# A change to a kernel

A Trainium2 kernel in Tile for eight cores. Each change is traced through the code before it is run; then its result is given, and at the end why.

## The inputs

From the reference program:

~~~python
D_MODEL = 1024
BATCH = 1
SEQ = 256
DEPTH = 2
D_RNN = D_MODEL
RG_HEADS = 4
RG_BLOCK = D_RNN // RG_HEADS
RG_CONV_WIDTH = 4
RG_C = 8.0
D_CONV = D_MODEL
CONV_KERNEL = 31
D_FF = D_MODEL * 7 // 2
N_EXPERTS = 8
TOP_K = 2
D_FF_EXPERT = D_MODEL * 7 // 2
RMS_EPS = 1e-6
LN_EPS = 1e-5
kernel_name = "hybrid_rglru_conformer_moe_trunk"
_drawn_inputs = setup_float32
def setup_float32(seed: int = 0) -> dict:
    key = jax.random.key(0)
    ks = jax.random.split(key, 32)
    f32 = jnp.float32
    n_even = (DEPTH + 1) // 2
    n_odd = DEPTH // 2
    def nrm(k, shape, fan_in):
        return jax.random.normal(k, shape, f32) * (fan_in ** -0.5)
    def small(k, shape, scale=0.02):
        return jax.random.normal(k, shape, f32) * scale
    u = jax.random.uniform(ks[11], (n_even, D_RNN), f32, minval=0.9, maxval=0.999)
    rec_lambda = jnp.log(u) - jnp.log1p(-u)
    return {
        "x": jax.random.normal(ks[0], (BATCH, SEQ, D_MODEL), f32),
        "norm_mix": 1.0 + small(ks[1], (DEPTH, D_MODEL)),
        "norm_ffn": 1.0 + small(ks[2], (DEPTH, D_MODEL)),
        "norm_out": 1.0 + small(ks[3], (D_MODEL,)),
        "rec_w_in": nrm(ks[4], (n_even, D_MODEL, 2 * D_RNN), D_MODEL),
        "rec_conv_w": nrm(ks[5], (n_even, RG_CONV_WIDTH, D_RNN), RG_CONV_WIDTH),
        "rec_conv_b": small(ks[6], (n_even, D_RNN)),
        "rec_gate_a_w": nrm(ks[7], (n_even, RG_HEADS, RG_BLOCK, RG_BLOCK), RG_BLOCK),
        "rec_gate_a_b": small(ks[8], (n_even, RG_HEADS, RG_BLOCK)),
        "rec_gate_x_w": nrm(ks[9], (n_even, RG_HEADS, RG_BLOCK, RG_BLOCK), RG_BLOCK),
        "rec_gate_x_b": small(ks[10], (n_even, RG_HEADS, RG_BLOCK)),
        "rec_lambda": rec_lambda,
        "rec_w_out": nrm(ks[12], (n_even, D_RNN, D_MODEL), D_RNN),
        "ffn_w_gate_up": nrm(ks[13], (n_even, D_MODEL, 2 * D_FF), D_MODEL),
        "ffn_w_down": nrm(ks[14], (n_even, D_FF, D_MODEL), D_FF),
        "cnv_w_pw1": nrm(ks[15], (n_odd, D_MODEL, 2 * D_CONV), D_MODEL),
        "cnv_b_pw1": small(ks[16], (n_odd, 2 * D_CONV)),
        "cnv_dw_w": nrm(ks[17], (n_odd, CONV_KERNEL, D_CONV), CONV_KERNEL),
        "cnv_dw_b": small(ks[18], (n_odd, D_CONV)),
        "cnv_ln_g": 1.0 + small(ks[19], (n_odd, D_CONV)),
        "cnv_ln_b": small(ks[20], (n_odd, D_CONV)),
        "cnv_w_pw2": nrm(ks[21], (n_odd, D_CONV, D_MODEL), D_CONV),
        "cnv_b_pw2": small(ks[22], (n_odd, D_MODEL)),
        "moe_router": nrm(ks[23], (n_odd, D_MODEL, N_EXPERTS), D_MODEL),
        "moe_w_gate_up": nrm(ks[24], (n_odd, N_EXPERTS, D_MODEL, 2 * D_FF_EXPERT), D_MODEL),
        "moe_w_down": nrm(ks[25], (n_odd, N_EXPERTS, D_FF_EXPERT, D_MODEL), D_FF_EXPERT),
    }
def setup_float32(seed=0):
    import zlib
    import numpy as np
    out = dict(_drawn_inputs(seed))
    spreads = {}
    factors = {'norm_out': 27.07,
     'rec_gate_a_b': 8.0,
     'rec_gate_x_b': 8.0,
     'cnv_ln_b': 2.967,
     'cnv_b_pw1': 3.46,
     'cnv_dw_b': 2.718,
     'cnv_ln_g': 2.818}
    for name, (base, spread) in spreads.items():
        noise = np.random.default_rng([zlib.crc32(name.encode()), seed]).standard_normal(out[name].shape)
        drawn = base * np.exp(spread * noise) if base else spread * noise
        out[name] = __import__('jax').numpy.asarray(drawn.astype(out[name].dtype))
    for name, factor in factors.items():
        out[name] = (out[name] * factor).astype(out[name].dtype)
    return out
def setup_inputs():
    return {k: jnp.asarray(v).astype(jnp.bfloat16) for k, v in setup_float32(0).items()}
~~~

## The kernel

This version passes the check below. Parts that the changes do not touch are left out, as marked.

~~~python
import concourse.bass as bass
import concourse.tile as tile
from concourse import mybir, masks
BF = mybir.dt.bfloat16
FH = mybir.dt.float16
F32 = mybir.dt.float32
U32 = mybir.dt.uint32
I32 = mybir.dt.int32
A = mybir.AluOpType
ACT = mybir.ActivationFunctionType
ET = mybir.EngineType
PSUM = bass.MemoryType.PSUM
# ... lines 13 to 15 left out
P = 128
T = 256
CAP = 128
CAPS = (80, 96, 112, 128)
FE = 3584
RMS_EPS = 1e-6
LN_EPS = 1e-5
def input_shard_spec():
    return {
# ... lines 25 to 28 left out
        "rec_conv_w": (None, None, HEAD),
        "rec_conv_b": (None, HEAD),
        "rec_lambda": (None, EIGHT),
        "rec_w_out": (None, None, EIGHT),
        "ffn_w_down": (None, EIGHT, None),
        "cnv_dw_w": (None, None, EIGHT),
        "cnv_dw_b": (None, EIGHT),
# ... lines 36 to 38 left out
def kernel(tc, ins, outs):
    with tc.manual_schedule(engines={ET.PE, ET.DVE, ET.Activation, ET.Pool, ET.SP}):
        body(tc, ins, outs)
def body(tc, ins, outs):
    nc = tc.nc
    out = outs[0]
    V, G, S, PE, SP = nc.vector, nc.gpsimd, nc.scalar, nc.tensor, nc.sync
# ... lines 46 to 50 left out
    def exchange_stats(dst, src, sdst, ssrc):
        with tc.collective(replica_groups=GROUPS, shared_outs=[dst, sdst], sems=2) as cc:
            r0, r1 = cc.sems
            i0 = cc.remote_dma_broadcast_einops(dst, src, remote_sem=r0, repeat="R p f -> S p R f")
            i1 = cc.remote_dma_broadcast_einops(sdst, ssrc(), remote_sem=r1, repeat="R p f -> S p R f")
            cc.wait_inc(r0, i0, acquire=[dst])
            cc.wait_inc(r1, i1, acquire=[sdst])
    def load(out, in_, after=None):
        d = SP.dma_start(out=out, in_=in_)
        if after is not None:
            tc.add_manual_dep(d.ins, after.ins.name, mybir.DependencyInfo(mybir.DependencyClass.Sync, mybir.DependencyReason.DATA), reason="pace")
        return d
    with (
        tc.tile_pool(name="persist", bufs=1) as pool,
        tc.tile_pool(name="work", bufs=1) as work,
        tc.tile_pool(name="region", bufs=1) as region,
        tc.tile_pool(name="psum", bufs=1, space=PSUM) as psum,
    ):
        def ps(tag, dt=F32, n=512):
            return psum.tile([P, n], dt, name="ps_" + tag, tag=tag)
        def at(offset, shape, dt, name):
            return region.tile(shape, dt, name=name, tag=name, offset=offset)
        def slot(tag, shape, dt, name):
            return work.tile(shape, dt, name=name, tag=tag)
        xs = slot("slot0", [P, 2, 1024], BF, "xs")
        for k in range(2):
# ... lines 77 to 91 stand in the diff
        wy = at(4096, [P, 8, P], BF, "wy")
        load(wy[:], w_in[:, :, bass.ds(pid * P, P)])
        gw = at(22528, [P, 2, 2, P], BF, "gw")
        for g, nm in enumerate(("rec_gate_a_w", "rec_gate_x_w")):
            load(gw[:, g], ins[nm][0, 0].rearrange("(k p) n -> p k n", p=P))
        xo = at(23552, [P, 2, P], BF, "xo")
        load(xo[:], ins["x"][0].rearrange("(k p) n -> p k n", p=P)[:, :, bass.ds(pid * P, P)])
        wout = at(20480, [P, 8, P], BF, "wout")
# ... lines 100 to 125 stand in the diff
        V.tensor_copy(identh[:], ident[:])
        identf = work.tile([P, P], F32, name="identf")
        V.tensor_copy(identf[:], ident[:])
        ident4 = at(24064, [P, P], BF, "ident4")
        V.tensor_scalar(ident4[:], ident[:], 4.0, None, A.mult)
        upper = work.tile([P, P], BF, name="upper")
# ... lines 132 to 145 stand in the diff
            pw = ps(tag)
            src = fill[:] if src is None else src
            for _ in range(n):
                PE.matmul(pw[:, 0:T], lhsT=onesb[:] if src.dtype == BF else identh[:], rhs=src, start=True, stop=True)
        def rstd(dst, src, n, eps):
            V.tensor_scalar(dst, src, 1.0 / n, eps, A.mult, A.add)
            np_, w = dst.shape
            G.tensor_tensor(dst, dst, mhalf[:np_, :w], A.pow)
        def spread(r2, name, o=None):
            dd = slot("dd", [P, 2, P], F32, "dd")
            pb = ps("m")
            for t in range(2):
                V.tensor_scalar(dd[:, t, :], identf[:], r2[:, t:t + 1], None, A.mult)
            for t in range(2):
                PE.matmul(pb[:, t * P:t * P + P], lhsT=onesf[:], rhs=dd[:, t, :], start=True, stop=True)
# ... lines 161 to 163 left out
            S.copy(rb[:], pb[:, 0:T])
            return rb
        veca = work.tile([P, 29], F32, name="veca")
        pv = ps("y0", BF, 1024)
        ss = work.tile([P, 2], F32, name="ss")
        rs = work.tile([P, 2], F32, name="rs")
        col = work.tile([P, 12], F32, name="col")
        junk = slot("slot4", [P, 2, 1024], BF, "junk")
        for t in range(2):
            S.activation(junk[:, t, :], xs[:, t, :], ACT.Square, accum_out=ss[:, t:t + 1])
        xT = slot("slot3", [P, 8, T], FH, "xT")
        pxs = [ps("g", BF, 1024), ps("u", BF, 1024)]
        for t in range(2):
# ... lines 177 to 185 stand in the diff
                S.activation(xT[:, k, :], src, ACT.Copy, scale=veca[:, 13 + k:14 + k])
            else:
                V.tensor_scalar(xT[:, k, :], src, veca[:, 13 + k:14 + k], None, A.mult)
        for k in range(8):
# ... lines 190 to 202 stand in the diff
        rb0 = spread(rs, "x")
        for k in range(8):
            PE.matmul(py[:, 0:T], lhsT=wy[:, k, :], rhs=xT[:, k, :], start=(k == 0), stop=(k == 7))
        for i in range(4):
            V.tensor_scalar(dgr[:, i, :], ident[:], veca[:, i:i + 1], None, A.mult)
# ... lines 208 to 236 stand in the diff
        tr = at(30752, [P, 2, T], F32, "tr")
        S.activation(tr[:, 0, :], pgr[:, 0:T], ACT.Tanh, scale=0.5, bias=col[:, 8:9])
        a2 = at(33824, [P, T], F32, "a2")
        S.activation(a2[:], tr[:, 0, :], ACT.Exp, scale=col[:, 6:7], bias=col[:, 6:7])
# ... lines 241 to 247 stand in the diff
        V.scalar_tensor_tensor(ge2[:], ty[:], 1.0, yv[:], A.add, A.mult)
        mu = at(34848, [P, T], F32, "mu")
        S.activation(mu[:], a2[:], ACT.Sqrt, scale=-1.0, bias=1.0)
        av = at(32800, [P, T], F32, "av")
        S.activation(av[:], a2[:], ACT.Sqrt)
        V.tensor_tensor(u[:], u[:], mu[:], A.mult)
        hs = at(36896, [P, T], F32, "hs")
        V.tensor_tensor_scan(hs[:], av[:], u[:], 0.0, A.mult, A.add)
        yh = at(64512, [P, T], FH, "yh")
        V.tensor_tensor(yh[:], hs[:], ge2[:], A.mult)
        S.activation(col[:, 7:8], col[:, 0:1], ACT.Silu)
# ... lines 259 to 265 stand in the diff
        V.tensor_scalar(hg[:], vecb[:, 1:2], 0.5, None, A.mult)
        dgc = at(49152, [P, 31, P], BF, "dgc")
        def taps(a, b):
            for j in range(a, b):
                m = V.tensor_scalar(dgc[:, j, :], ident[:], vecb[:, 2 + j:3 + j], 0.5, A.mult, A.mult)
            return m
        m_p1 = taps(0, 3)
# ... lines 273 to 279 stand in the diff
        for k in range(8):
            PE.matmul(ph[:, 0:T], lhsT=wout[:, k, :], rhs=yg[:, k, :], start=False, stop=(k == 7))
        h1b = at(65536 + 6720, [P, T], FH, "h1b")
        S.activation(h1b[:], ph[:, 0:T], ACT.Copy, scale=0.25)
        h1g = slot("slot0", [P, 8, T], FH, "h1g")
        sg1 = work.tile([P, 8, 2], F32, name="sg1")
        sg2 = work.tile([P, 8, 2], F32, name="sg2")
        pace = []
        def token_squares(src, name):
            def make():
                sq = at(66560 if name == "1" else 67584, [P, T], BF, "sq" + name)
                S.activation(sq[:], src, ACT.Square)
                pst = ps("y0")
                for t in range(2):
                    PE.matmul(pst[:, t:t + 1], lhsT=sq[:, t * P:t * P + P], rhs=onesb[:, 0:1], start=True, stop=True)
                st = work.tile([P, 2], F32, name="st" + name)
                pace.append(V.tensor_copy(st[:], pst[:, 0:2]))
                return st[:]
            return make
        exchange_stats(h1g[:], h1b[:], sg1[:], token_squares(h1b[:], "1"))
# ... lines 300 to 307 stand in the diff
            rstd(r2[:], r2[:], 1024, RMS_EPS)
            return r2
        hn = slot("slot3", [P, 8, T], FH, "hn")
        for k in range(8):
            V.tensor_scalar(hn[:, k, :], h1g[:, k, :], vecb[:, 34 + k:35 + k], None, A.mult)
        r1 = token_rstd(sg1, "a")
        gsrc = ins["moe_w_gate_up"][0, 0].rearrange("(k p) (h n) -> p k h n", p=P, h=2)
        dsrc = ins["moe_w_down"][0, 0].rearrange("(k p) n -> p k n", p=P)
        gu = [None] * 7
        wd = [None] * 7
# ... lines 318 to 322 left out
        bulk += [("d", 6, 0, 0), ("d", 6, 0, 1)]
        def load_bulk(n, after=None):
            for _ in range(n):
                kind, b, h, q = bulk.pop(0)
                if kind == "g":
                    if gu[b] is None:
                        gu[b] = pool.tile([P, 8, 2, 512], BF, name="gu%d" % b) if b < 6 else at(0, [P, 8, 2, 512], BF, "gu6")
                    load(gu[b][:, 4 * q:4 * q + 4, h, :], gsrc[:, 4 * q:4 * q + 4, h, b * 512:b * 512 + 512], after)
                else:
                    if wd[b] is None:
# ... lines 333 to 346 stand in the diff
                if i < 3:
                    for h in range(2):
                        PE.matmul(pf[i][:, h * T:h * T + T], lhsT=fgu[:, k, 3 * h + i, :], rhs=hn[:, k, :],
                                  start=(k == 0 and h == 0), stop=(k == 7 and h == 1))
                else:
# ... lines 352 to 364 stand in the diff
        for i in range(4):
            m = P if i < 3 else 64
            V.tensor_tensor(gs[0:m, i, :], pf[i][0:m, 0:T], rb1[0:m, :], A.mult)
            S.activation(gs[0:m, i, :], gs[0:m, i, :], ACT.Silu)
            usl = pf[i][:, T:2 * T] if i < 3 else pf[3][64:P, 0:T]
# ... lines 370 to 400 stand in the diff
            PE.matmul(ph2[:, 0:T], lhsT=identh[:], rhs=prt[:, k, :], start=False, stop=(k == 7))
        h2b = at(65536 + 7232, [P, T], FH, "h2b")
        V.tensor_copy(h2b[:], ph2[:, 0:T])
# ... lines 404 to 432 stand in the diff
        S.activation(tg[:], tg[:], ACT.Tanh, scale=0.5, bias=hg[:])
        tv = slot("slot1", [P, T], F32, "tv")
        V.tensor_tensor(tv[:], pvv[:, 0:T], rb2[:], A.mult)
        V.tensor_scalar(tv[:], tv[:], vecb[:, 0:1], None, A.add)
        up = at(65536 + 4096, [P, 30 + T], FH, "up")
        V.memset(up[:, 0:30], 0.0)
        V.scalar_tensor_tensor(up[:, 30:], tg[:], 1.0, tv[:], A.add, A.mult)
        pcv = ps("m")
        for j in range(24):
            PE.matmul(pcv[:, 0:T], lhsT=dgc[:, j, :], rhs=up[:, j:j + T], start=(j == 0), stop=False)
        cacc = at(67584, [P, T], FH, "cacc")
        V.tensor_scalar(cacc[:], up[:, 24:24 + T], wh[:, 0:1], None, A.mult)
        for j in range(25, 31):
            V.scalar_tensor_tensor(cacc[:], up[:, j:j + T], wh[:, j - 24:j - 23], cacc[:], A.mult, A.add)
        PE.matmul(pcv[:, 0:T], lhsT=identh[:], rhs=cacc[:], start=False, stop=True)
        uc = at(65024, [P, T], FH, "uc")
        S.activation(uc[:], pcv[:, 0:T], ACT.Identity, bias=vecb[:, 33:34])
        ut = work.tile([P, 8, 32], FH, name="ut")
        exchange(ut[:], uc[:].rearrange("p (s t) -> p s t", s=8), rearrange="R p S f -> S p R f")
# ... lines 452 to 486 stand in the diff
                PE.matmul(p3[32 * j:32 * j + 32, 0:T], lhsT=sl[:, k, :], rhs=pw2[:, k, j * T:j * T + T], start=(k == 0), stop=False)
        for k in range(8):
            j, o = k // 2, (k % 2) * P
            PE.matmul(p3[32 * j:32 * j + 32, o:o + P], lhsT=h2o[:, k, :], rhs=identh[:], start=False, stop=(k % 2 == 1))
        s3 = work.tile([P, 2], F32, name="s3")
        jk = slot("dd", [P, T], F32, "jk")
        def row_rstd(src, o, early=None, mid=None):
            S.activation(jk[:], src, ACT.Square, accum_out=s3[:, o:o + 1])
            if early:
                early()
            pr = ps("m")
            PE.matmul(pr[:, 0:1], lhsT=blk[:], rhs=s3[:, o:o + 1], start=True, stop=True)
# ... lines 499 to 503 left out
        hm = work.tile([P, T], FH, name="hm")
        V.tensor_tensor(hm[:], p3[:, 0:T], gfo[:, 0, :], A.mult)
        ha = slot("slot0", [P, 2, 1024], FH, "ha")
        gates = work.tile([32, 9], F32, name="gates")
        ga = work.tile([P, 2, 9], F32, name="ga")
        with tc.collective(replica_groups=GROUPS, shared_outs=[ha[:], ga[:]], sems=2) as cc:
            rh, rg = cc.sems
            inc = 0
            for j in range(4):
                for x in range(2):
                    inc += cc.remote_dma_broadcast_einops(
                        ha[:, x, j * T:j * T + T], hm[32 * j + 16 * x:32 * j + 16 * x + 16, :],
                        remote_sem=rh, repeat="R t f -> S (R t) f")
            ptr = ps("u", FH, 1024)
            hmT = work.tile([P, 2, P], FH, name="hmT")
            def early():
                for o in range(2):
                    PE.transpose(ptr[:, o * P:o * P + P], hm[:, o * P:o * P + P], identh[:])
            def mid():
                pace.append(V.tensor_copy(hmT[:], ptr[:, 0:2 * P].rearrange("p (a b) -> p a b", a=2)))
            r3 = row_rstd(p3[:, 0:T], 0, early, mid)
            plg = ps("g")
            for k in range(8):
                j, o = k // 2, k % 2
                PE.matmul(plg[0:32, 0:8], lhsT=hmT[:, o, 32 * j:32 * j + 32], rhs=rt[:, k, :], start=(k == 0), stop=(k == 7))
# ... lines 529 to 535 stand in the diff
            V.max_index(i8[:], m8[:], lgt[:])
            V.tensor_tensor(df[:, 0:1], df[:, 0:1], r3[0:32, :], A.mult)
            S.activation(df[:, 1:2], df[:, 0:1], ACT.Tanh, scale=0.5)
            V.tensor_copy(gates[:, 8:9], r3[0:32, :])
            i8f = work.tile([32, 2], F32, name="i8f")
            V.tensor_copy(i8f[:], i8[:, 0:2])
            gt = work.tile([32, 3, 8], F32, name="gt")
            for i in range(2):
                V.tensor_scalar(gt[:, i, :], iota[0:32, 0:8], i8f[:, i:i + 1], 0.5, A.is_equal, A.mult)
            V.tensor_tensor(gt[:, 2, :], gt[:, 0, :], gt[:, 1, :], A.subtract)
            V.tensor_tensor(gt[:, 0, :], gt[:, 0, :], gt[:, 1, :], A.add)
            m_p7 = V.scalar_tensor_tensor(gates[:, 0:8], gt[:, 2, :], df[:, 1:2], gt[:, 0, :], A.mult, A.add)
# ... lines 548 to 559 stand in the diff
        mr = work.tile([P, 2], F32, name="mr")
        V.tensor_tensor(mr[:], mk[:], ga[:, :, 8], A.mult)
        pp = ps("m")
        PE.matmul(pp[:, 0:2], lhsT=upper[:], rhs=mk[:], start=True, stop=False)
        PE.matmul(pp[:, 1:2], lhsT=onesb[:], rhs=mk[:, 0:1], start=False, stop=False)
        for x in range(2):
            PE.matmul(pp[:, 2:3], lhsT=onesb[:], rhs=mk[:, x:x + 1], start=False, stop=(x == 1))
        pos = work.tile([P, 3], F32, name="pos")
        V.tensor_copy(pos[:], pp[:, 0:3])
        hT = slot("slot3", [P, 8, CAP], FH, "hT")
        sel = work.tile([P, 2, CAP], FH, name="sel")
        selg = work.tile([P, 2, CAP], FH, name="selg")
# ... lines 572 to 574 left out
        def gather():
            for h in range(2):
                pgt = ps(("g", "u")[h])
                for kk in range(4):
                    for x in range(2):
                        PE.matmul(pgt[:, kk * CAP:kk * CAP + CAP], lhsT=ha[:, x, (4 * h + kk) * P:(4 * h + kk + 1) * P], rhs=sel[:, x, :], start=(x == 0), stop=(x == 1))
                S.copy(hT[:, 4 * h:4 * h + 2, :], pgt[:, 0:2 * CAP].rearrange("p (a b) -> p a b", a=2))
                V.tensor_copy(hT[:, 4 * h + 2:4 * h + 4, :], pgt[:, 2 * CAP:4 * CAP].rearrange("p (a b) -> p a b", a=2))
# ... lines 583 to 586 left out
        with nc.allow_low_precision("small integer"):
            V.tensor_reduce(arm[:], over[:], mybir.AxisListType.X, A.add)
        gather()
        gm = work.tile([P, 2], F32, name="gm")
        V.tensor_copy(gm[:], ga[:, :, bass.ds(pid, 1)].rearrange("p x o -> p (x o)"))
        select(selg, gm)
        sgT = work.tile([P, 2, 2, P], FH, name="sgT")
        sgs = slot("slot5", [P, 2, 512], F32, "sgs")
        ye = slot("slot2", [P, 2, 1024], FH, "ye")
        yo = slot("slot4", [P, 2, 1024], FH, "yo")
        am = [work.tile([P, 512], FH, name="am%d" % i) for i in range(2)]
        def act(b, n, o):
            pgb = ps("g2" if b % 2 == 0 else "g")
            pub = ps("u2" if b % 2 == 0 else "u")
            for h, dst in ((0, pgb), (1, pub)):
                for i in range(4):
                    for k in range(8):
                        PE.matmul(dst[:, i * n:i * n + n], lhsT=gu[b][:, k, h, i * P:i * P + P], rhs=hT[:, k, 0:n], start=(k == 0), stop=(k == 7))
            yield
# ... lines 606 to 632 stand in the diff
                if last:
                    scatter(n, o, h)
        def scatter(n, o, h):
            for x in range(2):
                po = ps(("g", "g2", "u", "u2")[2 * x + h])
                for i in range(o + 1):
                    m = P if i < o else n
                    PE.matmul(po[:], lhsT=sgT[0:m, i, x, :], rhs=ye[0:m, i, h * 512:h * 512 + 512], start=(i == 0), stop=(i == o))
                if x:
                    V.tensor_copy(yo[:, x, h * 512:h * 512 + 512], po[:])
                else:
# ... lines 644 to 661 stand in the diff
            inc = 0
            for j in range(4):
                for x in range(2):
                    inc += cc.remote_dma_broadcast_einops(
                        yr[32 * j + 16 * x:32 * j + 16 * x + 16, :, :], yo[:, x, j * T:j * T + T],
                        remote_sem=recv, rearrange="R (S t) f -> S t R f")
            cc.wait_inc(recv, inc, acquire=[yr[:]])
        pf3 = ps("y0")
        PE.matmul(pf3[:, 0:T], lhsT=identf[:], rhs=h3[:], start=True, stop=False)
# ... lines 671 to 673 left out
        of = work.tile([P, T], BF, name="of")
        V.scalar_tensor_tensor(of[:], pf3[:, 0:T], r4[:], gfo[:, 1, :], A.mult, A.mult)
        oa = slot("slot2", [P, 8, T], BF, "oa")
        exchange(oa[:], of[:], repeat="R p f -> S p R f")
# ... lines 678 to 680 left out
~~~

## The check

Each version is built for the chip and then run in the instruction-level simulator with its race detector on. The run must end, and the outputs must be finite and agree with the reference within bounds. A version can fail by a data race, a semaphore race, a deadlock, NaN or inf, wrong values, a read of memory that it has not written, or a refusal by the build. The simulator fills memory that was never written with NaN and refuses most reads of bytes that still belong to an earlier tile. Tile gives a tile its slot at its first write; tiles of one tag take their slots in the order in which the code first writes them, while other ready work may be reordered; a deadlock over slots is found when the kernel is built.

## Change 1, to the kernel above

~~~diff
--- before.py
+++ after.py
@@ -77,15 +77,18 @@
             load(xs[:, k, :], ins["x"][0, k * P:(k + 1) * P, :])
         pid = nc.partition_id()
         own = pid % 2
-        rowa = at(72704, [40, P], BF, "rowa")
-        q = nc.scalar
-        q.dma_start(out=rowa[13:29, :], in_=ins["norm_mix"].rearrange("l (k p) -> (l k) p", p=P))
+        rown = at(72704, [16, P], BF, "rown")
+        rowa = at(72704 + 256, [13, P], BF, "rowa")
+        S.dma_start(out=rown[:], in_=ins["norm_mix"].rearrange("l (k p) -> (l k) p", p=P))
+        ident = work.tile([P, P], BF, name="ident")
+        masks.make_identity(nc, ident[:])
         for i in range(2):
-            q.dma_start(out=rowa[4 * i:4 * i + 4, :], in_=ins["rec_conv_w"][0][:, i * P:i * P + P])
-        q.dma_start(out=rowa[8:10, :], in_=ins["rec_conv_b"][0].rearrange("(k p) -> k p", p=P))
+            G.dma_start(out=rowa[4 * i:4 * i + 4, :], in_=ins["rec_conv_w"][0][:, i * P:i * P + P])
+        G.dma_start(out=rowa[8:10, :], in_=ins["rec_conv_b"][0].rearrange("(k p) -> k p", p=P))
         G.dma_start(out=rowa[10:11, :], in_=ins["rec_gate_a_b"][0])
         G.dma_start(out=rowa[11:12, :], in_=ins["rec_gate_x_b"][0])
         G.dma_start(out=rowa[12:13, :], in_=ins["rec_lambda"][:, :])
+        rowb = at(72704 + 512, [82, P], BF, "rowb")
         w_in = ins["rec_w_in"][0].rearrange("(k p) n -> p k n", p=P)
         wx = at(0, [P, 8, T], BF, "wx")
         load(wx[:], w_in[:, :, bass.ds((pid // 2) * T + 1024, T)])
@@ -100,26 +103,22 @@
         load(wout[:], ins["rec_w_out"][0].rearrange("(k p) n -> p k n", p=P))
         fgu = at(6144, [P, 8, 7, P], BF, "fgu")
         fsrc = ins["ffn_w_gate_up"][0].rearrange("(k p) n -> p k n", p=P)
-        rowb = at(72704 + 512, [82, P], BF, "rowb")
         for h in range(2):
             load(fgu[:, :, 3 * h:3 * h + 3, :].rearrange("p k i n -> p k (i n)"), fsrc[:, :, bass.ds(pid * 448 + FE * h, 384)])
-            if h == 0:
-                load(rowb[2:33, :], ins["cnv_dw_w"][0])
-                load(rowb[0:2, :], ins["cnv_b_pw1"][0].rearrange("(h n) -> h n", h=2)[:, bass.ds(pid * P, P)])
-                load(rowb[33:34, :], ins["cnv_dw_b"][:, :])
-                load(rowb[34:50, :], ins["norm_ffn"].rearrange("l (k p) -> (l k) p", p=P))
-                for i, nm in enumerate(("cnv_ln_g", "cnv_ln_b", "cnv_b_pw2")):
-                    load(rowb[50 + 8 * i:58 + 8 * i, :], ins[nm][0].rearrange("(k p) -> k p", p=P))
         for h in range(2):
             load(fgu[:, :, 6, 64 * h:64 * h + 64], fsrc[:, :, bass.ds(pid * 448 + FE * h + 384, 64)])
         rt = work.tile([P, 8, 8], BF, name="rt")
         load(rt[:], ins["moe_router"][0].rearrange("(k p) e -> p k e", p=P))
-        ident = work.tile([P, P], BF, name="ident")
-        masks.make_identity(nc, ident[:])
+        load(rowb[0:2, :], ins["cnv_b_pw1"][0].rearrange("(h n) -> h n", h=2)[:, bass.ds(pid * P, P)])
+        fdn = at(40960, [P, 4, 1024], BF, "fdn")
+        load(fdn[:, 0:3, :], ins["ffn_w_down"][0, 0:384, :].rearrange("(k p) n -> p k n", p=P))
         onesb = work.tile([P, P], BF, name="onesb")
         V.memset(onesb[:], 1.0)
         onesf = work.tile([P, P], F32, name="onesf")
         V.memset(onesf[:], 1.0)
+        pw = ps("f")
+        for _ in range(11):
+            PE.matmul(pw[:, 0:P], lhsT=onesb[:], rhs=onesb[:], start=True, stop=True)
         mhalf = work.tile([P, 2], F32, name="mhalf")
         V.memset(mhalf[:], -0.5)
         identh = work.tile([P, P], FH, name="identh")
@@ -132,14 +131,18 @@
         G.affine_select(out=upper[:], in_=onesb[:], pattern=[[1, P]], compare_op=A.is_gt, fill=0.0, base=0, channel_multiplier=-1)
         iota = work.tile([P, CAP], FH, name="iota")
         G.iota(iota[:], [[1, CAP]], base=0, channel_multiplier=0, allow_small_or_imprecise_dtypes=True)
+        G.dma_start(out=rowb[2:33, :], in_=ins["cnv_dw_w"][0])
+        G.dma_start(out=rowb[33:34, :], in_=ins["cnv_dw_b"][:, :])
+        G.dma_start(out=rowb[34:50, :], in_=ins["norm_ffn"].rearrange("l (k p) -> (l k) p", p=P))
+        for i, nm in enumerate(("cnv_ln_g", "cnv_ln_b", "cnv_b_pw2")):
+            G.dma_start(out=rowb[50 + 8 * i:58 + 8 * i, :], in_=ins[nm][0].rearrange("(k p) -> k p", p=P))
         limits = work.tile([1, 4], F32, name="limits")
         for i, c in enumerate(CAPS):
             V.memset(limits[:, i:i + 1], float(c))
-        invh = work.tile([P, 2], FH, name="invh")
-        V.memset(invh[:, 0:1], 1.0 / 1024)
-        V.memset(invh[:, 1:2], -1.0 / 1024)
-        invf = work.tile([P, 1], F32, name="invf")
-        V.memset(invf[:], 1.0 / 1024)
+        invh = work.tile([P, P], FH, name="invh")
+        V.memset(invh[:], 1.0 / 1024)
+        invb = work.tile([P, P], BF, name="invb")
+        V.memset(invb[:], 1.0 / 1024)
         fill = work.tile([P, T], BF, name="fill")
         V.memset(fill[:], 0.5)
         def warm(n, src=None, tag="f"):
@@ -177,9 +180,12 @@
             for k in range(8):
                 PE.transpose(pxs[k // 4][:, (k % 4) * T + t * P:(k % 4) * T + t * P + P], xs[:, t, k * P:k * P + P], ident[:])
             if t == 0:
-                PE.transpose(pv[:, 0:29], rowa[0:29, :], ident[:29, :29])
-        V.tensor_copy(veca[:], pv[:, 0:29])
-        V.scalar_tensor_tensor(col[:, 0:1], veca[:, 12:13], -1.0, veca[:, 12:13], A.mult, A.min)
+                PE.transpose(pv[:, 0:16], rown[:], ident[:16, :16])
+                V.tensor_copy(veca[:, 13:29], pv[:, 0:16])
+                for _ in range(4):
+                    PE.matmul(pw[:, 0:P], lhsT=onesb[:], rhs=onesb[:], start=True, stop=True)
+        pv1 = ps("y1", BF, 1024)
+        PE.transpose(pv1[:, 0:13], rowa[:], ident[:13, :13])
         def gain(k):
             src = pxs[k // 4][:, (k % 4) * T:(k % 4) * T + T]
             if k % 3 == 2:
@@ -190,13 +196,13 @@
             gain(k)
             if k == 1:
                 rstd(rs[:], ss[:], 1024, RMS_EPS)
-        S.activation(col[:, 1:2], col[:, 0:1], ACT.Exp)
-        S.activation(col[:, 2:3], col[:, 1:2], ACT.Ln, bias=1.0)
-        S.activation(col[:, 11:12], col[:, 0:1], ACT.Exp)
+        V.tensor_copy(veca[:, 0:13], pv1[:, 0:13])
+        V.scalar_tensor_tensor(col[:, 0:1], veca[:, 12:13], -1.0, veca[:, 12:13], A.mult, A.min)
         dgr = at(38912, [P, 8, P], BF, "dgr")
         for i in range(4, 8):
             G.tensor_scalar(dgr[:, i, :], ident[:], veca[:, i:i + 1], None, A.mult)
         px0, px1, py = ps("g2"), ps("u2"), ps("y1")
+        warm(2)
         for k in range(8):
             PE.matmul(px0[:, 0:T], lhsT=wx[:, k, 0:P], rhs=xT[:, k, :], start=(k == 0), stop=(k == 7))
             PE.matmul(px1[:, 0:T], lhsT=wx[:, k, P:T], rhs=xT[:, k, :], start=(k == 0), stop=(k == 7))
@@ -208,29 +214,31 @@
         xpad = at(24576, [P, 2, T + 3], FH, "xpad")
         V.memset(xpad[:, :, 0:3], 0.0)
         rbs = at(65536, [P, T], F32, "rbs")
-        V.tensor_copy(rbs[:], rb0[:, 0:T])
+        S.copy(rbs[:], rb0[:, 0:T])
+        S.activation(col[:, 1:2], col[:, 0:1], ACT.Exp)
+        S.activation(col[:, 2:3], col[:, 1:2], ACT.Ln, bias=1.0)
+        S.activation(col[:, 11:12], col[:, 0:1], ACT.Exp)
         V.tensor_tensor(xpad[:, 0, 3:], px0[:, 0:T], rbs[:], A.mult)
         V.tensor_tensor(xpad[:, 1, 3:], px1[:, 0:T], rbs[:], A.mult)
         V.tensor_scalar(col[:, 3:4], veca[:, 12:13], -1.0, 0.0, A.mult, A.max)
         V.tensor_scalar(col[:, 8:10], veca[:, 10:12], 0.5, None, A.mult)
-        V.tensor_copy(col[:, 10:11], veca[:, bass.ds(own + 8, 1)])
-        V.tensor_tensor(col[:, 4:5], col[:, 2:3], col[:, 3:4], A.add)
-        V.tensor_scalar(col[:, 6:7], col[:, 4:5], -8.0, None, A.mult)
         yv = at(27680, [P, T], F32, "yv")
         V.tensor_tensor(yv[:], py[:, 0:T], rbs[:], A.mult)
         y2 = at(28704, [P, T], F32, "y2")
-        pc = ps("g")
+        pc = [ps("g"), ps("y0")]
         for h in range(2):
             for j in range(4):
-                PE.matmul(pc[:, h * T:h * T + T], lhsT=dgr[:, 4 * h + j, :], rhs=xpad[:, h, j:j + T], start=(j == 0), stop=(j == 3))
+                PE.matmul(pc[h][:, 0:T], lhsT=dgr[:, 4 * h + j, :], rhs=xpad[:, h, j:j + T], start=(j == 0), stop=(j == 3))
         xc = at(25632, [P, 2, T], FH, "xc")
-        V.tensor_scalar(xc[:, 0, :], pc[:, 0:T], veca[:, 8:9], None, A.add)
-        S.activation(xc[:, 1, :], pc[:, T:2 * T], ACT.Identity, bias=veca[:, 9:10])
+        V.tensor_scalar(xc[:, 0, :], pc[0][:, 0:T], veca[:, 8:9], None, A.add)
+        S.activation(xc[:, 1, :], pc[1][:, 0:T], ACT.Identity, bias=veca[:, 9:10])
         S.activation(y2[:], yv[:], ACT.Square)
         pgr, pgi = ps("u"), ps("g2")
         for g, dst in ((0, pgr), (1, pgi)):
             for k in range(2):
                 PE.matmul(dst[:, 0:T], lhsT=gw[:, g, k, :], rhs=xc[:, k, :], start=(k == 0), stop=(k == 1))
+        V.tensor_tensor(col[:, 4:5], col[:, 2:3], col[:, 3:4], A.add)
+        V.tensor_scalar(col[:, 6:7], col[:, 4:5], -8.0, None, A.mult)
         V.tensor_scalar(y2[:], y2[:], 0.044715, 1.0, A.mult, A.add)
         V.tensor_tensor(y2[:], y2[:], yv[:], A.mult)
         ty = at(29728, [P, T], F32, "ty")
@@ -241,7 +249,7 @@
         S.activation(tr[:, 1, :], pgi[:, 0:T], ACT.Tanh, scale=0.5, bias=col[:, 9:10])
         S.activation(ty[:], y2[:], ACT.Tanh, scale=0.7978845608028654)
         xcf = at(26656, [P, T], F32, "xcf")
-        V.tensor_scalar(xcf[:], pc[:, bass.ds(own * T, T)], col[:, 10:11], None, A.add)
+        V.tensor_copy(xcf[:], xc[:, bass.ds(own, 1), :].rearrange("p o t -> p (o t)"))
         u = at(35872, [P, T], F32, "u")
         V.scalar_tensor_tensor(u[:], tr[:, 1, :], 1.0, xcf[:], A.add, A.mult)
         ge2 = at(37920, [P, T], F32, "ge2")
@@ -259,7 +267,8 @@
         yg = slot("slot2", [P, 8, T], FH, "yg")
         exchange(yg[:], yh[:], repeat="R p f -> S p R f")
         vecb = work.tile([P, 74], F32, name="vecb")
-        pv2 = ps("y0", BF, 1024)
+        pv2 = ps("m", BF, 1024)
+        warm(20)
         PE.transpose(pv2[:, 0:74], rowb[0:74, :], ident[:74, :74])
         V.tensor_copy(vecb[:], pv2[:, 0:74])
         hg = work.tile([P, 1], F32, name="hg")
@@ -273,7 +282,7 @@
         taps(3, 11)
         wh = work.tile([P, 7], F32, name="wh")
         V.tensor_scalar(wh[:], vecb[:, 26:33], 0.5, None, A.mult)
-        warm(10, yh[:])
+        warm(12, yh[:])
         ph = ps("m")
         for t in range(2):
             PE.matmul(ph[:, t * P:t * P + P], lhsT=xo[:, t, :], rhs=ident4[:], start=(t == 0), stop=False)
@@ -300,8 +309,9 @@
         pw1 = at(57344, [P, 2, 8, P], BF, "pw1")
         psrc = ins["cnv_w_pw1"][0].rearrange("(k p) n -> p k n", p=P)
         load(pw1[:, 0], psrc[:, :, bass.ds(pid * P, P)], after=m_p1)
-        taps(11, 22)
-        warm(10, h1b[:])
+        load(pw1[:, 1], psrc[:, :, bass.ds(pid * P + 1024, P)])
+        taps(11, 24)
+        warm(14, h1b[:])
         def token_rstd(sg, name):
             r2 = work.tile([P, 2], F32, name="r2" + name)
             V.tensor_reduce(r2[:], sg[:].rearrange("p r t -> p t r"), mybir.AxisListType.X, A.add)
@@ -333,14 +343,11 @@
                         wd[b] = at((24576, 32768, 40960, 49152, 57344, 65536, 16384)[b], [P, 4, 1024], BF, "wd%d" % b)
                     load(wd[b][:, 2 * q:2 * q + 2, :], dsrc[:, 4 * b + 2 * q:4 * b + 2 * q + 2, :], after)
                 after = None
-        fdn = at(40960, [P, 4, 1024], BF, "fdn")
-        load(fdn[:, 0:3, :], ins["ffn_w_down"][0, 0:384, :].rearrange("(k p) n -> p k n", p=P), after=pace[0])
-        load(fdn[0:64, 3, :], ins["ffn_w_down"][0, 384:448, :])
-        load(pw1[:, 1], psrc[:, :, bass.ds(pid * P + 1024, P)])
+        load(fdn[0:64, 3, :], ins["ffn_w_down"][0, 384:448, :], after=pace[0])
         g4 = at(22528, [4, 2, T], BF, "g4")
         load(g4[:, 0, :], ins["norm_ffn"][1].rearrange("(j f) -> j f", j=4))
         load(g4[:, 1, :], ins["norm_out"].rearrange("(j f) -> j f", j=4))
-        load_bulk(5)
+        load_bulk(8)
         pf = [ps("g"), ps("g2"), ps("u"), ps("u2")]
         for i in range(4):
             for k in range(8):
@@ -352,13 +359,6 @@
                     PE.matmul(pf[3][:, 0:T], lhsT=fgu[:, k, 6, :], rhs=hn[:, k, :], start=(k == 0), stop=(k == 7))
             if i == 0:
                 rb1 = spread(r1, "a", 65536)
-                taps(22, 24)
-        blk = work.tile([P, P], F32, name="blk")
-        for j in range(4):
-            V.tensor_scalar(blk[:, 32 * j:32 * j + 32], identf[:, 0:32], 1.0 / 1024, None, A.mult)
-            for i in range(1, 4):
-                V.scalar_tensor_tensor(blk[:, 32 * j:32 * j + 32], identf[:, 32 * i:32 * i + 32], 1.0 / 1024,
-                                       blk[:, 32 * j:32 * j + 32], A.mult, A.add)
         actf = at(61440, [P, 4, T], FH, "actf")
         gs = slot("slot5", [P, 4, T], F32, "gs")
         us = slot("slot2", [P, 4, T], F32, "us")
@@ -370,31 +370,47 @@
             V.tensor_tensor(us[0:m, i, :], usl, rb1[P - m:P, :], A.mult)
             V.tensor_tensor(actf[0:m, i, :], us[0:m, i, :], gs[0:m, i, :], A.mult)
         part = slot("slot4", [P, 8, T], FH, "part")
-        pd = [ps("y0"), ps("y1"), ps("g"), ps("g2")]
+        pd = [ps("y0"), ps("y1"), ps("g"), ps("g2"), ps("u")]
         def fdown(bk, i):
             m = P if i < 3 else 64
-            for c in range(2):
-                PE.matmul(pd[bk][:, c * T:c * T + T], lhsT=fdn[0:m, i, (2 * bk + c) * P:(2 * bk + c + 1) * P], rhs=actf[0:m, i, :],
-                          start=(i == 0 and c == 0), stop=(i == 3 and c == 1))
+            w = 2 if bk < 3 else 1
+            for c in range(w):
+                ch = 2 * bk + c if bk < 4 else 7
+                PE.matmul(pd[bk][:, c * T:c * T + T], lhsT=fdn[0:m, i, ch * P:ch * P + P], rhs=actf[0:m, i, :],
+                          start=(i == 0 and c == 0), stop=(i == 3 and c == w - 1))
         for i in range(3):
             fdown(0, i)
             fdown(1, i)
         fdown(0, 3)
         fdown(1, 3)
-        for bk in (2, 3):
-            for i in range(4):
-                fdown(bk, i)
+        for i in range(4):
+            fdown(2, i)
+        for i in range(4):
+            fdown(3, i)
+            fdown(4, i)
         for bk in range(3):
             o = part[:, 2 * bk:2 * bk + 2, :].rearrange("p a b -> p (a b)")
-            if bk % 2:
+            if bk == 1:
                 V.tensor_copy(o, pd[bk][:])
             else:
                 S.copy(o, pd[bk][:])
         m_p3 = V.tensor_copy(part[:, 6, :], pd[3][:, 0:T])
-        S.copy(part[:, 7, :], pd[3][:, T:2 * T])
+        S.copy(part[:, 7, :], pd[4][:, 0:T])
         prt = slot("slot1", [P, 8, T], FH, "prt")
         exchange(prt[:], part[:], rearrange="R p S f -> S p R f")
-        warm(11, part[:, 6, :])
+        s4 = at(70208, [4, 4, 32], BF, "s4")
+        V.tensor_copy(s4[:], ident[0:4, 0:4].unsqueeze(2).to_broadcast([4, 4, 32]))
+        pgg = ps("y0")
+        PE.matmul(pgg[:], lhsT=s4[:].rearrange("p a b -> p (a b)"), rhs=g4[:].rearrange("p a b -> p (a b)"), start=True, stop=True)
+        gfo = work.tile([P, 2, T], BF, name="gfo")
+        S.copy(gfo[:].rearrange("p a b -> p (a b)"), pgg[:])
+        blk = work.tile([P, P], F32, name="blk")
+        for j in range(4):
+            V.tensor_scalar(blk[:, 32 * j:32 * j + 32], identf[:, 0:32], 1.0 / 1024, None, A.mult)
+            for i in range(1, 4):
+                V.scalar_tensor_tensor(blk[:, 32 * j:32 * j + 32], identf[:, 32 * i:32 * i + 32], 1.0 / 1024,
+                                       blk[:, 32 * j:32 * j + 32], A.mult, A.add)
+        warm(16, part[:, 6, :])
         ph2 = ps("m")
         PE.matmul(ph2[:, 0:T], lhsT=identh[:], rhs=h1b[:], start=True, stop=False)
         for k in range(8):
@@ -404,29 +420,25 @@
         h2g = slot("slot2", [P, 8, T], FH, "h2g")
         exchange_stats(h2g[:], h2b[:], sg2[:], token_squares(ph2[:, 0:T], "2"))
         load_bulk(1, after=m_p3)
-        s4 = work.tile([4, 4, 32], BF, name="s4")
-        V.tensor_copy(s4[:], ident[0:4, 0:4].unsqueeze(2).to_broadcast([4, 4, 32]))
-        pgg = ps("u")
-        PE.matmul(pgg[:], lhsT=s4[:].rearrange("p a b -> p (a b)"), rhs=g4[:].rearrange("p a b -> p (a b)"), start=True, stop=True)
-        gfo = work.tile([P, 2, T], BF, name="gfo")
-        S.copy(gfo[:].rearrange("p a b -> p (a b)"), pgg[:])
-        warm(8, h2b[:])
+        warm(13, h2b[:])
         hn2 = slot("slot3", [P, 8, T], FH, "hn2")
+        r2 = token_rstd(sg2, "b")
         for k in range(8):
             V.tensor_scalar(hn2[:, k, :], h2g[:, k, :], veca[:, 21 + k:22 + k], None, A.mult)
-            if k == 3:
-                r2 = token_rstd(sg2, "b")
         pw2 = at(0, [P, 8, 1024], BF, "pw2")
         w2src = ins["cnv_w_pw2"][0].rearrange("(k p) n -> p k n", p=P)
         for h in range(2):
             load(pw2[:, 4 * h:4 * h + 4, :], w2src[:, 4 * h:4 * h + 4, :], after=pace[1])
-        load_bulk(1)
+        load_bulk(2)
         pvg, pvv = ps("g"), ps("u")
         for k in range(8):
             PE.matmul(pvg[:, 0:T], lhsT=pw1[:, 1, k, :], rhs=hn2[:, k, :], start=(k == 0), stop=(k == 7))
-        for k in range(8):
-            PE.matmul(pvv[:, 0:T], lhsT=pw1[:, 0, k, :], rhs=hn2[:, k, :], start=(k == 0), stop=(k == 7))
+        def pvv_part(ks):
+            for k in ks:
+                PE.matmul(pvv[:, 0:T], lhsT=pw1[:, 0, k, :], rhs=hn2[:, k, :], start=(k == 0), stop=(k == 7))
+        pvv_part(range(0, 3))
         rb2 = spread(r2, "b", 66560 + 2048)
+        pvv_part(range(3, 8))
         warm(8)
         tg = at(66560, [P, T], F32, "tg")
         V.tensor_tensor(tg[:], pvg[:, 0:T], rb2[:], A.mult)
@@ -452,35 +464,31 @@
         h2o = work.tile([P, 8, 32], FH, name="h2o")
         m_p5 = V.tensor_copy(h2o[:], h2g[:, :, bass.ds(pid * 32, 32)])
         V.tensor_tensor(h2o[:], h2o[:], vecb[:, 66:74].unsqueeze(2).to_broadcast([P, 8, 32]), A.add)
-        warm(5, uc[:])
-        usq = at(65536 + 4672, [P, 8, 32], F32, "usq")
-        V.tensor_tensor(usq[:], ut[:], ut[:], A.mult)
-        load_bulk(4, after=m_p5)
-        pl = ps("g")
-        for i in range(2):
-            for k in range(8):
-                PE.matmul(pl[0:32, i:i + 1], lhsT=ut[:, k, :], rhs=invh[:, i:i + 1], start=(i == 0 and k == 0), stop=False)
-        for k in range(8):
-            PE.matmul(pl[0:32, 2:3], lhsT=usq[:, k, :], rhs=invf[:, 0:1], start=False, stop=(k == 7))
-        warm(6)
-        lst = work.tile([32, 4], F32, name="lst")
-        V.tensor_copy(lst[:, 0:3], pl[0:32, 0:3])
-        V.scalar_tensor_tensor(lst[:, 3:4], lst[:, 0:1], lst[:, 1:2], lst[:, 2:3], A.mult, A.add)
-        V.tensor_scalar(lst[:, 3:4], lst[:, 3:4], 0.0, LN_EPS, A.max, A.add)
-        G.tensor_tensor(lst[:, 3:4], lst[:, 3:4], mhalf[0:32, 0:1], A.pow)
-        ld = work.tile([32, 2, 32], F32, name="ld")
-        pb2 = ps("u")
-        for i, c in enumerate((1, 3)):
-            V.tensor_scalar(ld[:, i, :], identf[0:32, 0:32], lst[:, c:c + 1], None, A.mult)
-            PE.matmul(pb2[:, 32 * i:32 * i + 32], lhsT=onesf[0:32, :], rhs=ld[:, i, :], start=True, stop=True)
+        S.activation(col[:, 8:9], col[:, 11:12], ACT.Sqrt)
+        warm(9, uc[:])
+        load_bulk(5, after=m_p5)
+        pl, pq = ps("g"), ps("u")
+        for k in range(8):
+            PE.matmul(pl[:, 0:32], lhsT=invh[:], rhs=ut[:, k, :], start=(k == 0), stop=(k == 7))
         un = at(65536 + 5696, [P, 8, 32], F32, "un")
-        V.tensor_tensor(un[:], ut[:], pb2[:, 0:32].unsqueeze(1).to_broadcast([P, 8, 32]), A.add)
-        V.tensor_tensor(un[:], un[:], pb2[:, 32:64].unsqueeze(1).to_broadcast([P, 8, 32]), A.mult)
-        V.tensor_tensor(un[:], un[:], vecb[:, 50:58].unsqueeze(2).to_broadcast([P, 8, 32]), A.mult)
-        V.tensor_tensor(un[:], un[:], vecb[:, 58:66].unsqueeze(2).to_broadcast([P, 8, 32]), A.add)
+        V.tensor_tensor(un[:], ut[:], pl[:, 0:32].unsqueeze(1).to_broadcast([P, 8, 32]), A.subtract)
+        usq = at(65536 + 4672, [P, 8, 32], BF, "usq")
+        S.activation(usq[:], un[:], ACT.Square)
+        ug = slot("slot1", [P, 8, 32], F32, "ug")
+        V.tensor_tensor(ug[:], un[:], vecb[:, 50:58].unsqueeze(2).to_broadcast([P, 8, 32]), A.mult)
+        warm(8)
+        for k in range(8):
+            PE.matmul(pq[:, 0:32], lhsT=invb[:], rhs=usq[:, k, :], start=(k == 0), stop=(k == 7))
+        vr = work.tile([P, 2, 32], F32, name="vr")
+        V.tensor_scalar(vr[:, 0, :], pq[:, 0:32], 1.0, LN_EPS, A.mult, A.add)
+        S.activation(vr[:, 0, :], vr[:, 0, :], ACT.Sqrt)
+        S.activation(col[:, 9:10], col[:, 0:1], ACT.Silu)
+        V.reciprocal(vr[:, 1, :], vr[:, 0, :])
+        V.tensor_tensor(ug[:], ug[:], vr[:, 1, :].unsqueeze(1).to_broadcast([P, 8, 32]), A.mult)
+        V.tensor_tensor(ug[:], ug[:], vecb[:, 58:66].unsqueeze(2).to_broadcast([P, 8, 32]), A.add)
         sl = work.tile([P, 8, 32], FH, name="sl")
-        S.activation(sl[:], un[:], ACT.Silu)
-        warm(9)
+        S.activation(sl[:], ug[:], ACT.Silu)
+        warm(14)
         p3 = ps("g2")
         for k in range(8):
             for j in range(4):
@@ -529,7 +537,7 @@
             lgt = work.tile([32, 8], F32, name="lgt")
             V.tensor_copy(lgt[:], plg[0:32, 0:8])
             m8 = work.tile([32, 8], F32, name="m8")
-            V.max(m8[:], lgt[:])
+            pace.append(V.max(m8[:], lgt[:]))
             df = work.tile([32, 2], F32, name="df")
             V.tensor_tensor(df[:, 0:1], m8[:, 0:1], m8[:, 1:2], A.subtract)
             i8 = work.tile([32, 8], U32, name="i8")
@@ -548,12 +556,12 @@
             ginc = 0
             for x in range(2):
                 ginc += cc.remote_dma_broadcast_einops(ga[:, x, :], gates[16 * x:16 * x + 16, :], remote_sem=rg, repeat="R t e -> S (R t) e")
-            load_bulk(1, after=pace[2])
+            load_bulk(1, after=pace[3])
             cc.wait_inc(rh, inc, acquire=[ha[:]])
             cc.wait_inc(rg, ginc, acquire=[ga[:]])
         h3 = work.tile([P, T], F32, name="h3")
         V.tensor_copy(h3[:], p3[:, 0:T])
-        warm(7, hmT[:].rearrange("p a b -> p (a b)"))
+        warm(15, hmT[:].rearrange("p a b -> p (a b)"))
         load_bulk(len(bulk), after=m_p7)
         mk = work.tile([P, 2], BF, name="mk")
         V.tensor_scalar(mk[:], ga[:, :, bass.ds(pid, 1)].rearrange("p x o -> p (x o)"), 0.0, None, A.is_gt)
@@ -606,27 +614,31 @@
             S.activation(sgs[:, b % 2, 0:4 * n], pgb[:, 0:4 * n], ACT.Silu)
             V.tensor_tensor(am[b % 2][:, 0:4 * n], sgs[:, b % 2, 0:4 * n], pub[:, 0:4 * n], A.mult)
             yield
-        def first(o):
+        def down(yp, b, n, order):
+            w = CAP if b < 2 else n
+            for i, h in order:
+                PE.matmul(yp[h][:], lhsT=am[b % 2][:, i * w:i * w + CAP], rhs=wd[b][:, i, h * 512:h * 512 + 512],
+                          start=(b == 0 and i == 0), stop=(b == 6 and i == 3))
+        both = [(i, h) for i in range(4) for h in range(2)]
+        def head(yp, o):
             a = act(0, CAP, o)
             next(a)
             psg = ps("m", FH, 1024)
             for x in range(2):
                 PE.transpose(psg[:, x * P:x * P + P], selg[:, x, :], identh[:])
+            next(a)
+            a = act(1, CAP, o)
+            next(a)
+            down(yp, 0, CAP, both)
             V.tensor_copy(sgT[:, o, :, :], psg[:, 0:2 * P].rearrange("p (a b) -> p a b", a=2))
             next(a)
-        def rest(n, last, o):
-            yp = [ps("y0"), ps("y1")]
-            def down(b, order):
-                w = CAP if b == 0 else n
-                for i, h in order:
-                    PE.matmul(yp[h][0:n, :], lhsT=am[b % 2][:, i * w:i * w + n], rhs=wd[b][:, i, h * 512:h * 512 + 512],
-                              start=(b == 0 and i == 0), stop=(b == 6 and i == 3))
-            for b in range(1, 7):
+        def rest(yp, n, last, o):
+            for b in range(2, 7):
                 a = act(b, n, o)
                 next(a)
-                down(b - 1, [(i, h) for i in range(4) for h in range(2)])
+                down(yp, b - 1, n, both)
                 next(a)
-            down(6, [(i, h) for h in range(2) for i in range(4)])
+            down(yp, 6, n, [(i, h) for h in range(2) for i in range(4)])
             for h in range(2):
                 S.copy(ye[0:n, o, h * 512:h * 512 + 256], yp[h][0:n, 0:256])
                 V.tensor_copy(ye[0:n, o, h * 512 + 256:h * 512 + 512], yp[h][0:n, 256:512])
@@ -644,18 +656,19 @@
                     S.copy(yo[:, x, h * 512:h * 512 + 512], po[:])
         dispatch = {e: nc.values_load(arm[0:1, 0:1], engines=[e], min_val=0, max_val=4) for e in (ET.PE, ET.DVE, ET.Activation)}
         hint = tc.switch_hint(dispatch, 5, "expert")
-        first(0)
+        yp = [ps("y0"), ps("y1")]
+        head(yp, 0)
         for case in tc.Switch(dispatch, 5, hint):
             if case < 4:
-                rest(CAPS[case], True, 0)
+                rest(yp, CAPS[case], True, 0)
             else:
-                rest(CAP, False, 0)
+                rest(yp, CAP, False, 0)
                 V.tensor_scalar(pos[:], pos[:], -float(CAP), None, A.add)
                 select(sel, mr)
                 gather()
                 select(selg, gm)
-                first(1)
-                rest(CAP, True, 1)
+                head(yp, 1)
+                rest(yp, CAP, True, 1)
         yr = slot("slot1", [P, 8, T], FH, "yr")
         with tc.collective(replica_groups=GROUPS, shared_outs=[yr[:]], sems=1) as cc:
             (recv,) = cc.sems
~~~

### Trace

1. The hunks in order.
   - Rows: `rowa` splits into `rown` (72704) and `rowa` (72960); queues change; `ident` and `rowb` (73216) move up.
   - Loads: `rowb` goes to Pool except `[0:2]`; `fdn[:, 0:3]` loads early at 40960; PE warm matmuls go on bank "f".
   - Constants: `invh` becomes [P,P], `invb` is new, `invf` goes.
   - Two transposes into "y0" and "y1"; `veca` is copied in two parts.
   - `col` order moves; `rbs` goes to ScalarE; `col[:, 10]` is dropped.
   - `pc` becomes banks "g" and "y0"; `xcf` reads `xc`.
   - `pv2` goes to "m"; warm counts, taps and `pw1` load move; `load_bulk` 5→8, 1→2, 4→5.
   - `pd` gets a fifth bank "u"; `s4`, `gfo`, `blk` move.
   - `pvv` is split; LayerNorm is rewritten; `pace[3]` is added.
   - Experts: `head`/`rest` share `yp`; `down` writes all 128 rows.

2. Row loads. `rown` has 16 rows, and `norm_mix` (2×1024 over 128) gives 16. `rowa` rows are 0–3, 4–7, 8–9, 10, 11, 12, which is all 13. `rowb` is 0–1, 2–32, 33, 34–49, 50–73; the transpose reads `rowb[0:74]`. Bytes are 72704–72960, 72960–73216 and 73216–73472, so they do not overlap. `h1b` (72256–72768) and `h2b` (72768–73280) reuse bytes of these only after the transposes that read them.

3. `veca`. Does any read precede its write? `gain` reads columns 13–20, from `V.tensor_copy(veca[:, 13:29], pv[:, 0:16])` in the t==0 pass. Columns 0–12 are first read at `col[:, 0:1]`, directly after `V.tensor_copy(veca[:, 0:13], pv1[:, 0:13])`. `dgr` on Pool and VectorE comes later. Columns 21–28 for `hn2` lie within the first copy. `py = ps("y1")` is first written after `pv1` is read, so the tag turns over in order.

4. Bank "f". The outer `pw` gets 11 matmuls, then 4 in the t==0 pass. `warm` binds its own local `pw`; its first printed call is `warm(2)`, after those four, so the outer tile is not written after its successor.

5. Early `fdn`. It covers 40960–49152. `dgr` ends at 38912+2048 = 40960, `dgc` starts at 49152, and `ge2` ends at 38944. Chunk 3 rows 0–63 arrive later; `fdown` uses m=64 for i=3, so rows 64–127 are never read.

6. `col`. Column 10 had one printed reader, `xcf`, now replaced. Column 4 reads columns 2 and 3 after `Ln` and the max; column 6 precedes the `a2` Exp. The late `col[:, 8:9]` and `col[:, 9:10]` writes follow the Tanh readers and are scratch; column 11 is Exp, so Sqrt sees a positive number. `xcf` is the bias-added convolution in fp16, which is what the gates already read.

7. `pc`. Each half has its own bank, with start at j=0 and stop at j=3. "y0" held `pv`, copied long before; "g" held `pxs[0]`, consumed by `gain`. `pv2` on "m" follows `rbs` reading `rb0`, and `ph` follows the `vecb` copy.

8. `pd`. Chunks are bk 0–2 → 0..5, bk 3 → 6, bk 4 → 7, matching the `part` copies. For w=1, stop is i==3 and c==0. For w=2 only c=0, i=0 has start; the Trainium skill's PSUM page says first_mm clears the bits of the whole bank, so c=1 overwrites its columns first and then adds. "u" was `pf[2]`, read before `actf[:, 2]` is complete.

9. `s4`, `gfo`, `blk`. `s4` takes 70208–70464. `up` ends at 69632+572 = 70204, `usq` comes later at 70208, and `rb1` ends at 66560. `pgg` on "y0" waits for the copy of `pd[0]`, and the next "y0" tile is the `pst` of stats 2. `g4` is loaded before `load_bulk(8)`, and its bytes at 22528 belonged to the finished `gw`. `blk` is complete before `row_rstd`.

10. Bulk loads. Could earlier pieces wait on tiles not yet released? Lines 318–322, which order `bulk`, are left out. `gu0`–`gu5` are in `persist` and wait on nothing; the visible tail is `("d", 6, ...)`. No printed line shows a cycle.

11. `pace`. Appends are stats 1 (0), stats 2 (1), `mid` (2), `V.max` (3). `mid` is passed to `row_rstd`, whose left-out lines call it; index 3 is the `V.max` if it does so once.

12. LayerNorm. `invh` [128,128] times `ut` over 8 blocks gives the mean on all partitions; `un = ut - mean`. `invb` times the bf16 squares gives the variance; then sqrt, reciprocal, bias, Silu, the gain having been multiplied into `ug` before. Each VectorE operation has at most one PSUM input (`pl` or `pq`). 1/1024 is exact in both dtypes, and bf16 rounding of squares averages over 1024 terms. `ug` in slot1 follows `tv`, whose last read is the `up` write; `yr` follows later. `un` is 71232–72256, ending at `h1b`.

13. `pvv` split. k=0 starts and k=7 stops in "u"; the `spread` between them writes "m". `r2` is set before `hn2`, and `rb2` uses it after.

14. Space. New: `invh` 256, `invb` 256, `vr` 256. Gone: `invh` 32, `invf` 32, `lst` 32, `ld` 256, `s4` 256, padded to 32. Net is 768 − 608 = +160 bytes. Fixed: `persist` 98304, region 73728, slots 25600, sum 197632; against about 212,800 this leaves about 15,200. Printed `work` tiles, padded: constants 3392; `veca` to `rt` 384; `vecb` to the r2 tiles 640; `gfo` to `s3` 3360; `hm` to `hmT` 1184; router tiles 256; `h3` 1024; `mk` to `selg` 1120; `gm` to `of` 3616. The sum is 14976, leaving about 220 for the few small tiles on left-out lines (`over`, `arm`, row scales). It is tight, but they are about 32 bytes each.

15. Experts. `head`: act(0), act(1), down(0). `rest`: b=2..6, first trip down(1), last down(6). For b<2 the stride is 128. For b≥2 and n=80, i=3 reads columns 240–367 while act wrote 0–319. Are 320–367 unwritten? act(0) and act(1) ran with n=CAP, so both `am` tiles have all 512 columns written and finite. The extra columns go to `yp` rows 80–127, while readers use `yp[h][0:n]`. With n=112, i=3 reads 336–463; with n=128, 384–511.

16. `yp` across the Switch. It is made before the Switch, "y0" and "y1" have no other printed writer until `pf3`, and start occurs once per pass at b=0, i=0. Case 4 runs `rest`, copies `ye`, then `head(yp, 1)` restarts the same tiles, with the write-after-read tracked. `psg` on "m" follows the `pos` copy. act(1) uses "g"/"u" after `gather` is copied out.

17. Weighing. No certain fault appears. The riskiest access is the `am` read past 4n, closed by act(0) and act(1) at CAP. The remaining risks are the 160 bytes of growth in a nearly full SBUF and the unseen bulk order. The forecast is that it passes.

Verdict before the run: it passes the check (chance of passing: 80 in 100).

### Result

The version passed the check.

## Why change 1 passed

A near version deadlocked:

~~~text
concourse.bass_interp.DeadlockException: Deadlock detected!
Tile ps_y0_3343 (needed by I-3482, InstMatmult from kernel.py::620) is waiting for a slot of tag 'y0' of pool 'psum' (bufs=1); all of that tag's slots are held by ps_y0_1157.
If the tiles on a line above must be live at the same time, raise bufs= for their tag or give some of them another tag.
Core 0, ins I-3483, InstMatmult from kernel.py::620 deadlocked waiting for instruction I-3482, InstMatmult from kernel.py::620 to start in instruction I-3483
Core 0, ins I-3484, InstMatmult from kernel.py::620 deadlocked waiting for instruction I-3483, InstMatmult from kernel.py::620 to start in instruction I-3484
[cut]
~~~

From that version to this one:

~~~diff
--- before.py
+++ after.py
@@ -181,6 +181,6 @@
                 PE.transpose(pxs[k // 4][:, (k % 4) * T + t * P:(k % 4) * T + t * P + P], xs[:, t, k * P:k * P + P], ident[:])
             if t == 0:
-                PE.transpose(pv[:, 13:29], rown[:], ident[:16, :16])
-                V.tensor_copy(veca[:, 13:29], pv[:, 13:29])
+                PE.transpose(pv[:, 0:16], rown[:], ident[:16, :16])
+                V.tensor_copy(veca[:, 13:29], pv[:, 0:16])
                 for _ in range(4):
                     PE.matmul(pw[:, 0:P], lhsT=onesb[:], rhs=onesb[:], start=True, stop=True)
@@ -618,9 +618,8 @@
             w = CAP if b < 2 else n
             for i, h in order:
-                PE.matmul(yp[h][0:n, :], lhsT=am[b % 2][:, i * w:i * w + n], rhs=wd[b][:, i, h * 512:h * 512 + 512],
+                PE.matmul(yp[h][:], lhsT=am[b % 2][:, i * w:i * w + CAP], rhs=wd[b][:, i, h * 512:h * 512 + 512],
                           start=(b == 0 and i == 0), stop=(b == 6 and i == 3))
         both = [(i, h) for i in range(4) for h in range(2)]
-        def head(o):
-            yp = [ps("y0"), ps("y1")]
+        def head(yp, o):
             a = act(0, CAP, o)
             next(a)
@@ -634,5 +633,4 @@
             V.tensor_copy(sgT[:, o, :, :], psg[:, 0:2 * P].rearrange("p (a b) -> p a b", a=2))
             next(a)
-            return yp
         def rest(yp, n, last, o):
             for b in range(2, 7):
@@ -659,5 +657,6 @@
         dispatch = {e: nc.values_load(arm[0:1, 0:1], engines=[e], min_val=0, max_val=4) for e in (ET.PE, ET.DVE, ET.Activation)}
         hint = tc.switch_hint(dispatch, 5, "expert")
-        yp = head(0)
+        yp = [ps("y0"), ps("y1")]
+        head(yp, 0)
         for case in tc.Switch(dispatch, 5, hint):
             if case < 4:
@@ -669,5 +668,6 @@
                 gather()
                 select(selg, gm)
-                rest(head(1), CAP, True, 1)
+                head(yp, 1)
+                rest(yp, CAP, True, 1)
         yr = slot("slot1", [P, 8, T], FH, "yr")
         with tc.collective(replica_groups=GROUPS, shared_outs=[yr[:]], sems=1) as cc:
~~~

The change opens the accumulators before the Switch, and the overflow arm runs the head part a second time. With one slot per tag in `psum` (`bufs=1`), a second pair of "y0"/"y1" tiles inside that arm would be the easiest break.

The passing code creates the pair once, `yp = [ps("y0"), ps("y1")]`. It hands the same tiles to `head(yp, 0)`, to every `rest(yp, ...)` and to `head(yp, 1)`. No new slot is needed: the second pass starts its group again in the same tiles, by `start=(b == 0 and i == 0)`, after the copies into `ye`.

In the near version `head` made its own pair, and the arm ran `rest(head(1), CAP, True, 1)`. The message names `ps_y0_3343`, needed by a matmul, waiting for tag 'y0' while `ps_y0_1157` holds all its slots. The message places that matmul at line 620, which the diff shows to be the one in `down`, so the waiting tile belongs to a pair made by `head`. The repair takes away only the pair of `head(1)`, and the wait went with it: the first name is the pair of `head(1)`, the second that of `head(0)`. The first pair is also used in the other arms, so its release likely cannot come inside this one.

The rule on slots comes from the message. The near version differs also in the `pv` columns and the `down` operand shapes. The message names the `down` matmul (line 620) only as the instruction that needs the slot; neither difference changes which tiles hold slots.

On a chip. No chip run of this version is shown, and a pass in the simulator leaves that open.

The trace in hindsight. The forecast was right. Step 16 decided it: `yp` is made before the Switch and passed to both `head` calls. It did not say that a new pair in the arm would deadlock.

The words of step 16, "have no other printed writer until `pf3`", hold for the stretch they speak of, from the making of `yp` to `pf3`.



Step 10 rested on left-out lines 318–322, step 11 on 499–503, and step 14 on unseen tiles. The pass settles space and build-time slot order.

To carry over. When a helper that opens an accumulator in a one-slot PSUM tag is called before a Switch and again inside an arm, and the first call's tile is also used in the arms, check that both calls use one tile made before the Switch, or raise `bufs=` or give one of the tiles another tag.
